# A change to a kernel

A Trainium2 kernel in raw Bass. Each change is traced through the code before it is run; then its result is given, and at the end why.

## The inputs

From the reference program:

~~~python
D_MODEL = 1024
BATCH = 1
SEQ = 512
DEPTH = 1
GLA_HEADS = 4
GLA_QK = D_MODEL // 2
GLA_V = D_MODEL
GLA_DK = GLA_QK // GLA_HEADS
GLA_DV = GLA_V // GLA_HEADS
GLA_LOWRANK = 16
GLA_LOGIT_NORM = 16.0
HGRN_EXPAND = 128
HGRN_HEADS = D_MODEL // HGRN_EXPAND
HGRN_K = D_MODEL
HGRN_V = D_MODEL
HGRN_DV = HGRN_V // HGRN_HEADS
D_FF = ((8 * D_MODEL // 3 + 255) // 256) * 256
CONV_W = 3
CHUNK = 64
EPS = 1e-6
IN_SIZES = (GLA_QK, GLA_QK, GLA_V, GLA_V, GLA_LOWRANK,
            HGRN_K, HGRN_K, HGRN_V, HGRN_V, D_MODEL, D_MODEL)
D_IN = sum(IN_SIZES)
kernel_name = "hybrid_gla_hgrn2_convffn_adaln"
_drawn_inputs = setup_inputs
def setup_inputs(seed: int = 0) -> dict:
    key = jax.random.key(seed)
    ks = jax.random.split(key, 20)
    def nrm(k, shape, scale):
        return jax.random.normal(k, shape, jnp.float32) * scale
    return {
        "x": nrm(ks[0], (BATCH, SEQ, D_MODEL), 1.0),
        "c": nrm(ks[1], (BATCH, D_MODEL), 1.0),
        "w_ada": nrm(ks[2], (DEPTH, D_MODEL, 6 * D_MODEL), 0.5 * D_MODEL ** -0.5),
        "b_ada": nrm(ks[3], (DEPTH, 6 * D_MODEL), 0.02),
        "norm_mix_w": 1.0 + nrm(ks[4], (DEPTH, D_MODEL), 0.02),
        "w_in": nrm(ks[5], (DEPTH, D_MODEL, D_IN), D_MODEL ** -0.5),
        "w_gk2": nrm(ks[6], (DEPTH, GLA_LOWRANK, GLA_QK), GLA_LOWRANK ** -0.5),
        "b_gk2": nrm(ks[7], (DEPTH, GLA_QK), 0.1),
        "gla_norm_w": 1.0 + nrm(ks[8], (DEPTH, GLA_DV), 0.02),
        "hgrn_lb": nrm(ks[9], (DEPTH + 1, HGRN_K), 0.1),
        "hgrn_norm_w": 1.0 + nrm(ks[10], (DEPTH, HGRN_DV), 0.02),
        "w_out": nrm(ks[11], (DEPTH, D_MODEL, D_MODEL), D_MODEL ** -0.5),
        "norm_ffn_w": 1.0 + nrm(ks[12], (DEPTH, D_MODEL), 0.02),
        "w_up": nrm(ks[13], (DEPTH, D_MODEL, 2 * D_FF), D_MODEL ** -0.5),
        "conv_w": nrm(ks[14], (DEPTH, CONV_W, 2 * D_FF), CONV_W ** -0.5),
        "conv_b": nrm(ks[15], (DEPTH, 2 * D_FF), 0.02),
        "w_down": nrm(ks[16], (DEPTH, D_FF, D_MODEL), D_FF ** -0.5),
        "final_norm_w": 1.0 + nrm(ks[17], (D_MODEL,), 0.02),
    }
def setup_inputs(seed=0):
    import zlib
    import numpy as np
    out = dict(_drawn_inputs(seed))
    spreads = {}
    factors = {'b_ada': 2.736,
     'norm_mix_w': 8.0,
     'w_gk2': 2.728,
     'b_gk2': 8.0,
     'gla_norm_w': 27.145,
     'hgrn_lb': 8.0,
     'hgrn_norm_w': 22.985,
     'norm_ffn_w': 22.748,
     'conv_b': 21.99,
     'final_norm_w': 8.503}
    for name, (base, spread) in spreads.items():
        noise = np.random.default_rng([zlib.crc32(name.encode()), seed]).standard_normal(out[name].shape)
        drawn = base * np.exp(spread * noise) if base else spread * noise
        out[name] = __import__('jax').numpy.asarray(drawn.astype(out[name].dtype))
    for name, factor in factors.items():
        out[name] = (out[name] * factor).astype(out[name].dtype)
    return out
~~~

## The kernel

This version passes the check below. Parts that the changes do not touch are left out, as marked.

~~~python
from contextlib import ExitStack
import concourse.bass as bass
from concourse import mybir
F32 = mybir.dt.float32
F32R = mybir.dt.float32r
BF16 = mybir.dt.bfloat16
U32 = mybir.dt.uint32
ALU = mybir.AluOpType
ACT = mybir.ActivationFunctionType
P = 128
D = 1024
T = 512
KT = D // P
TT = T // P
CHUNK = 64
NCH = T // CHUNK
# ... lines 17 to 38 left out
U_DOWN = U_UP + 2 * FT
U_END = U_DOWN + FT
RING, RAW = 6, 3
AHEAD = 4
LAST = 18
S_A, S_HQ, S_B = 8, 12, 14
N_ACT, N_DVE = 16, 10
B_PROJ, B_MISC, B_STATE, B_O = 0, 2, 4, 6
V_BANKS = (0, 1, 4, 5)
OUT_BANKS = (0, 1, 4, 5)
TAKE_AFTER = (0, 1, 3, 5)
MISC_Z = 2
# ... lines 51 to 57 stand in the diff
V_TAP0, V_TAP1, V_TAP2 = 128, 172, 256
PIECES = KT // 2
SUMS_AFTER = {(0, 0): 1, (1, 2): 2, (3, 2): 3}
TURN_AFTER = {(0, 1): 1, (1, 3): 2, (3, 3): 3}
def slot(u):
    return u % RING
def raw_slot(u):
    return (u - AHEAD) % RAW
def raw_count(u):
    return (u - AHEAD) // RAW + 1
def act_count(n):
    return n + 1 if n < S_HQ else n - 1
# ... lines 70 to 89 left out
def build(nc, x, c, w_ada, b_ada, norm_mix_w, w_in, w_gk2, b_gk2, gla_norm_w, hgrn_lb, hgrn_norm_w,
          w_out, norm_ffn_w, w_up, conv_w, conv_b, w_down, final_norm_w, out):
    ctx = ExitStack()
    with ctx:
        def sem(name):
            return ctx.enter_context(nc.semaphore(name))
# ... lines 96 to 101 left out
        w_hi = sb("w_hi", [P, RING, KT, P], F32R)
        w_lo = sb("w_lo", [P, RING, KT, P], F32R)
        h_hi = sb("h_hi", [P, KT, T], F32R)
        h_lo = sb("h_lo", [P, KT, T], F32R)
        vecs = sb("vecs", [P, 3 * P])
        ada = sb("ada", [P, 48])
        ident = sb("ident", [P, P])
        ones = sb("ones", [P, P])
        cols = sb("cols", [P, 64])
        eps_c, one_c = cols[:, 0:1], cols[:, 1:2]
        c_act = cols[:, 2:10]
        a_mix = cols[:, 10:18]
# ... lines 114 to 120 stand in the diff
        lrT = sb("lrT", [P, T])
        gk2 = sb("gk2", [P, T])
        gk2_g = sb("gk2_g", [P, P])
        scan_mask = sb("scan_mask", [P, T], BF16)
        causal = sb("causal", [P, P])
        init = ExitStack()
        si = sbuf(init)
        xT = si("xT", [P, KT, T])
        rows = si("rows", [P, 3, P])
        c_row = si("c_row", [KT, P])
        c_rep = si("c_rep", [P, KT, 32])
# ... lines 132 to 141 left out
        sm = sbuf(mix)
        merged = sm("merged", [P, KT, T])
        ada_w = sm("ada_w", [P, 2, D])
        ada_acc = sm("ada_acc", [P, D])
        v = sm("v", [P, TT, 4 * P])
        qs = sm("qs", [P, 2, T])
        ks = sm("ks", [P, 2, T])
        qe = sm("qe", [P, 2, T])
        kp = sm("kp", [P, 2, T])
        bcum = sm("bcum", [P, 2, T])
        d_ref = sm("d_ref", [P, 2, T])
        d_last = sm("d_last", [P, 2, T])
        lg = sm("lg", [P, 2, T])
# ... lines 155 to 163 stand in the diff
        rms = sm("rms", [P, 3 * TT])
        rn = sm("rn", [P, 3 * TT])
        gnw_b = sm("gnw_b", [P, 2 * P])
        hnw_b = sm("hnw_b", [P, P])
        mix.close()
        sf = sbuf(ctx)
        prod = sf("prod", [P, FT, T])
        hres = sf("hres", [P, KT, T])
        hres_tok = sf("hres_tok", [P, TT, D])
        conv = sf("conv", [P, 6, T])
        n_tmp = sf("n_tmp", [P, 2, T])
# ... lines 175 to 181 left out
        ps = ctx.enter_context(nc.psum_tensor("ps", [P, 8, T], F32))
# ... lines 183 to 198 left out
        mask_made = sem("mask_made")
# ... lines 200 to 227 left out
        taken_act = sem("taken_act")
        taken_dve = sem("taken_dve")
        ada_used = sem("ada_used")
        ada_made = sem("ada_made")
        gk2_made = sem("gk2_made")
        z_done = sem("z_done")
        z_made = sem("z_made")
        soft_step = sem("soft_step")
        ln_made = sem("ln_made")
        sig_made = sem("sig_made")
        la_made = sem("la_made")
# ... lines 239 to 244 stand in the diff
        kT_made = sem("kT_made")
        scored = sem("scored")
        sT_made = sem("sT_made")
        u_done = sem("u_done")
        state_made = sem("state_made")
        o_done = sem("o_done")
        sq_made = sem("sq_made")
        rn_made = sem("rn_made")
        nw_in = sem("nw_in")
        nw_made = sem("nw_made")
        sides_made = sem("sides_made")
        gated = sem("gated")
        rms_made = sem("rms_made")
        y_made = sem("y_made")
# ... lines 259 to 288 left out
        fin_weighed = sem("fin_weighed")
        fin_made = sem("fin_made")
        fin_last_act = sem("fin_last_act")
        fin_last_dve = sem("fin_last_dve")
        def unit_view(w):
            return w[0].rearrange("(k p) c -> p k c", p=P)
        win_v, wout_v, wup_v, wada_v = map(unit_view, (w_in, w_out, w_up, w_ada))
        wdown_v = w_down[0].rearrange("(f p) n -> f p n", p=P)
        def prod_wait(eng, g, n):
            m, gg = (n - 2, g) if n >= 2 else (n - 2 + NU, g - 1)
            if m < S_A:
# ... lines 300 to 308 stand in the diff
            sp.dma_start(c_row[:], c[0].rearrange("(r p) -> r p", p=P)).then_inc(c_in, 16)
            for t in range(TT):
                sp.dma_start(x_tok[:, t], x[0, t * P:(t + 1) * P, :]).then_inc(x_in[t], 16)
            for i in range(PIECES):
                if i >= 2:
                    sp.wait_ge(ada0_summed, i - 1)
                for a in range(2):
                    c0 = a * D + 2 * i * P
                    sp.dma_start(ada_w0[:, i % 2, :, a], wada_v[:, :, c0:c0 + 2 * P]).then_inc(ada0_in[i], 16)
                for a in range(2):
                    c0 = VALUES[2 * a][0]
# ... lines 320 to 326 left out
            def ada_loads(g, ms):
                for m in ms:
# ... lines 329 to 332 left out
                    sp.dma_start(ada_w[:, m % 2], wada_v[:, m, bass.ds(g * D + 2 * D, D)]
                                 ).then_inc(ada_in[m % 2], 16)
            def group_loads(g, first):
                for n in range(NU):
# ... lines 337 to 339 left out
                    if first and n == S_A:
                        sp.dma_start(gnw_b[:], gla_norm_w.to_broadcast([P, 2 * P])).then_inc(nw_in, 16)
                        sp.dma_start(hnw_b[:], hgrn_norm_w.to_broadcast([P, P])).then_inc(nw_in, 16)
                    if not (first and n < AHEAD):
                        load(u, win_v[:, :, bass.ds(g * step + c0, P)],
# ... lines 345 to 354 left out
            for j in range(KT):
                load(U_OUT + j, wout_v[:, :, j * P:(j + 1) * P], U_OUT + j - RAW + 1)
                if j == 5:
# ... lines 358 to 362 left out
                    sp.dma_start(fw_b[:], final_norm_w.rearrange("(a d) -> a d", a=1).to_broadcast([P, D])
                                 ).then_inc(fw_in, 16)
                if j == 7:
                    sp.wait_ge(gf_saved, 16)
                    sp.dma_start(gf_b[:], gf_dram.rearrange("(a d) -> a d", a=1).to_broadcast([P, D])
                                 ).then_inc(gf_in, 16)
            with sp.Fori(0, 7) as r:
                for m in range(6):
                    u = U_UP + m
                    load(u, wup_v[:, :, bass.ds(r * 3 * P + (m // 2) * P + (m % 2) * D_FF, P)],
# ... lines 373 to 376 left out
            with sp.Fori(0, 3) as r:
                for m in range(6):
                    u = U_DOWN + m
                    load(u, wdown_v[bass.ds(r * 6 + m, 1)].rearrange("a p n -> (a p) n"), r * 6 + u - RAW + 1)
# ... lines 381 to 386 left out
            for half, made in ((1, fin_last_dve), (0, fin_last_act)):
                sp.wait_ge(made, 1)
                d = slice(half * T, (half + 1) * T)
                sp.dma_start(out[0, (TT - 1) * P:T, d], prod[:, 4 + 2 * (TT - 1) + half]).then_inc(out_done, 16)
            sp.wait_ge(out_done, 16 * (TT + 1))
        @block.gpsimd
        def _(pool):
# ... lines 394 to 397 left out
                               pattern=[[-1, P]], channel_multiplier=1).then_inc(const_made, 1)
            pool.memset(w_lr[:], 0.0).then_inc(w_lr_zero, 1)
            pool.memset(gk2[:], 0.0).then_inc(gk2_zero, 1)
            pool.wait_ge(w_lr_zero, 1)
            pool.dma_start(w_lr[:, :, 0:LOWRANK], win_v[:, :, GLR:GLR + LOWRANK]).then_inc(w_lr_in, 16)
            pool.wait_ge(gk2_zero, 1)
            for j in range(4):
                pool.dma_start(gk2[32 * j:32 * j + LOWRANK, :], w_gk2[0]).then_inc(gk2_in, 16)
            pool.memset(scan_mask[:], 1.0).then_inc(mask_made, 1)
            pool.memset(causal[:], 1.0).then_inc(mask_made, 1)
            pool.wait_ge(mask_made, 2)
# ... lines 409 to 416 stand in the diff
                s = h % 2
# ... lines 418 to 423 stand in the diff
                pool.wait_ge(taken_act, g * N_ACT + act_count(n))
                pool.tensor_tensor(sg[:, j % 2, 0:2 * P], sg[:, j % 2, 0:2 * P], sg[:, j % 2, 2 * P:T], ALU.mult
                                   ).then_inc(sides_made, 1)
                pool.wait_ge(taken_dve, g * N_DVE + dve_count(n))
                pool.wait_ge(sides_made, g * 2 * TT + j + 1)
                pool.tensor_tensor(gate[:, j], gate[:, j], sg[:, j % 2, 0:2 * P], ALU.mult).then_inc(gated, 1)
            def both(g, t):
                pool.wait_ge(y_made, g * 3 * TT + TT + 2 * t + 2)
                pool.tensor_tensor(gate[:, t], gate[:, t], gate[:, TT + t], ALU.add).then_inc(summed, 1)
            def group(g, first):
                pool.wait_ge(taken_act, g * N_ACT + act_count(4 if first else 0))
# ... lines 435 to 450 left out
            with pool.Fori(0, 7) as r:
                for q in range(3):
                    pool.wait_ge(gate_made, r * 3 + q + 1)
                    pool.wait_ge(conv_made, r * 6 + 2 * q + 2)
                    pool.tensor_tensor(prod[:, bass.ds(r * 3 + q, 1), :].rearrange("p a t -> p (a t)"),
                                       conv[:, 2 * q], conv[:, 2 * q + 1], ALU.mult).then_inc(prod_made, 1)
            pool.wait_ge(gate_made, 22)
            pool.wait_ge(conv_made, 44)
            pool.tensor_tensor(prod[:, 21], conv[:, 0], conv[:, 1], ALU.mult).then_inc(prod_made, 1)
        @block.scalar
        def _(act):
# ... lines 462 to 473 left out
            def row(dst, src, n):
                act.dma_start(rows[dst % P:dst % P + n, dst // P, :], src).then_inc(rows_in, 16)
# ... lines 476 to 484 left out
            act.activation(cols[:, 62:63], one_c, ACT.Sigmoid).then_inc(start_act, 1)
            act.wait_ge(c_turned, 1)
            act.activation(c_act, ps[:, 1, 0:KT], ACT.Sigmoid).then_inc(start_act, 1)
            act.activation(cols[:, 61:62], one_c, ACT.Sqrt).then_inc(start_act, 1)
# ... lines 489 to 529 left out
            def exps(g, h, inv):
                s = h % 2
                act.wait_ge(d_made, g * 6 + 2 * h + 2)
                if h == 2:
                    act.wait_ge(o_done, g * 3 + 1)
                else:
                    act.wait_ge(o_done, g * 3)
                act.activation(kp[:, s], d_last[:, s], ACT.Exp, scale=-inv).then_inc(exp_made, 1)
                act.activation(decay[:, h], bcum[:, s, CHUNK - 1::CHUNK], ACT.Exp, scale=inv).then_inc(exp_made, 1)
                act.activation(ks[:, s], d_ref[:, s], ACT.Exp, scale=-inv).then_inc(exp_made, 1)
                act.activation(qs[:, s], d_ref[:, s], ACT.Exp, scale=inv).then_inc(exp_made, 1)
                act.activation(qe[:, s], bcum[:, s], ACT.Exp, scale=inv).then_inc(exp_made, 1)
# ... lines 542 to 548 left out
            def take_kT(g, h):
                act.wait_ge(turned, g * 3 + h + 1)
                act.wait_ge(u_done, g * 3 + (1 if h == 2 else 0))
                act.activation(kT[:, h % 2].rearrange("p t c -> p (t c)"), ps[:, MISC_T[h]], ACT.Copy
                               ).then_inc(kT_made, 1)
            def gla_rms(g):
                act.wait_ge(o_done, g * 3 + 1)
# ... lines 556 to 561 left out
            def hgrn_rms(g):
                for i in range(2 * TT):
                    w, t = i // TT, i % TT
                    if t == 0:
                        act.wait_ge(o_done, g * 3 + 2 + w)
# ... lines 567 to 570 left out
                act.activation(cols[:, 62:63], one_c, ACT.Sigmoid)
            def root(g, i, a, b, dv):
                act.wait_ge(sq_made, g * 12 + b)
                act.wait_ge(y_made, g * 12)
                act.activation(rn[:, a:b], rms[:, a:b], ACT.Ln, bias=eps_c, scale=SCALE2 / dv).then_inc(rms_made, 1)
                act.wait_ge(rms_made, g * 2 + i + 1)
                act.activation(rn[:, a:b], rn[:, a:b], ACT.Exp, scale=-0.5).then_inc(rn_made, 1)
            def take_merged(g):
                act.wait_ge(xT_out, 16)
                act.wait_ge(mt_done, g * TT + TT)
                for i in range(2):
                    act.activation(merged[:, bass.ds(g * 2 + i, 1), :].rearrange("p a t -> p (a t)"),
                                   ps[:, B_STATE + i], ACT.Copy).then_inc(merged_made, 1)
# ... lines 584 to 591 left out
            def group(g, first, last):
                v0 = 0 if first else 2
                q0 = 4 if first else 0
                for n in range(NU):
# ... lines 596 to 599 left out
                    if n == 8:
                        for i in range(2):
                            act.wait_ge(sig_made, g * 4 + i + 1)
                            act.activation(lg[:, i], lg[:, i], ACT.Ln, bias=lb[:, bass.ds(g * 2 + i, 1)],
                                           scale=omlb[:, bass.ds(g * 2 + i, 1)]).then_inc(ln_made, 1)
# ... lines 605 to 626 left out
                    elif n == q0:
                        act.wait_ge(qq_made, g * 6)
                        act.activation(qry[:, 1], bank, ACT.Copy).then_inc(taken_act, 1)
                    elif n == q0 + 1:
                        act.wait_ge(kk_made, g * 6)
                        act.activation(key[:, 1], bank, ACT.Copy).then_inc(taken_act, 1)
                    elif n in (6, 7):
# ... lines 634 to 637 left out
                        else:
                            act.wait_ge(kk_made, g * 6 + 2)
                        act.activation(lg[:, i], bank, ACT.Sigmoid).then_inc(sig_made, 1)
                        act.activation(key[:, i], bank, ACT.Sigmoid, scale=-1.0).then_inc(taken_act, 1)
                    elif S_HQ <= n < S_B:
                        act.wait_ge(qq_made, g * 6 + 2)
# ... lines 644 to 661 left out
            for k in (6, 7):
                act.activation(h_hi[:, k], ps[:, B_STATE + k - 6], ACT.Copy).then_inc(m_hi_made, 1)
            split_hi(U_OUT + 4, 16 * raw_count(U_OUT + 4), U_OUT)
            split_hi(U_OUT + 5, 16 * raw_count(U_OUT + 5), U_OUT)
            act.activation(cols[:, 62:63], one_c, ACT.Ln).then_inc(start_act, 1)
# ... lines 667 to 685 left out
            def conv_unit(r, m):
# ... lines 687 to 691 left out
                act.activation(conv[:, m], ps[:, m], ACT.Identity, bias=vecs[:, bass.ds(ch + V_CONVB, 1)],
                               scale=vecs[:, bass.ds(ch + V_TAP2, 1)]).then_inc(conv_a, 1)
# ... lines 694 to 706 left out
            def prod_hi(r, f, free, dst=None):
                act.wait_ge(prod_made, r * 6 + f + 1)
                act.wait_ge(proj_done, free)
                act.activation(dst if dst is not None else h_hi[:, f % 6], prod[:, bass.ds(r * 6 + f, 1), :].rearrange("p a t -> p (a t)"),
# ... lines 711 to 730 left out
            act.activation(cols[:, 62:63], one_c, ACT.Sqrt).then_inc(start_act, 1)
            for t in range(TT):
                for half in range(2):
                    act.wait_ge(fin_step, 4 * t + 2 * half + 2)
                    act.activation(prod[:, half], hres_tok[:, t, half * T:(half + 1) * T], ACT.Square,
                                   accum_out=fss[:, 2 * t + half:2 * t + half + 1]).then_inc(fsq_made, 1)
# ... lines 737 to 749 left out
        def _(dve):
# ... lines 751 to 757 left out
            dve.memset(cols[:, 0:1], EPS).then_inc(cols_made, 1)
            dve.memset(cols[:, 1:2], 1.0).then_inc(cols_made, 1)
            dve.memset(qscale, float(SCALE2) ** 0.5).then_inc(cols_made, 1)
            dve.wait_ge(start_act, 2)
            dve.tensor_tensor(c_act, ps[:, 1, 0:KT], c_act, ALU.mult).then_inc(start_dve, 1)
            dve.wait_ge(start_dve, 1)
            dve.tensor_copy(c_rep[:], c_act.unsqueeze(2).to_broadcast([P, KT, 32])).then_inc(c_rep_made, 1)
            def ada0_finish(i):
# ... lines 766 to 773 left out
                dve.scalar_tensor_tensor(out=a_mix[:, k0:k0 + 2], in0=ada[:, 8 + k0:10 + k0], scalar=1.0,
                                         in1=vecs[:, V_NMIX + k0:V_NMIX + k0 + 2],
                                         op0=ALU.add, op1=ALU.mult).then_inc(ada0_made, 1)
                dve.wait_ge(ada0_made, 2 * i + 2)
            def x_scaled(k):
# ... lines 779 to 781 left out
                dve.scalar_tensor_tensor(out=xs[:, k % 2], in0=xT[:, k], scalar=a_mix[:, k:k + 1], in1=rb[:],
                                         op0=ALU.mult, op1=ALU.mult).then_inc(xs_made, 1)
# ... lines 784 to 793 left out
            for t in range(TT):
                if t == TT - 1:
                    dve.wait_ge(start_act, 7)
                    dve.tensor_scalar(rst, ssq, 1.0 / D, EPS, ALU.mult, ALU.add).then_inc(start_dve, 1)
# ... lines 798 to 803 left out
            for t in range(TT):
                dve.tensor_scalar(h_full[:, 7, t * P:(t + 1) * P], ident[:], rst[:, t:t + 1], None,
                                  ALU.mult).then_inc(rdiag_made, 1)
# ... lines 807 to 836 left out
            dve.tensor_tensor(lb, lbt[:, 1], lbt[:, 4], ALU.mult).then_inc(start_dve, 1)
            dve.wait_ge(start_dve, 9)
            dve.tensor_scalar(omlb, lb, -1.0, 1.0, ALU.mult, ALU.add).then_inc(start_dve, 1)
            dve.wait_ge(gk2_in, 4 * 16)
            def decays(g, h, b):
                b3 = bcum[:, b].rearrange("p (c t) -> p c t", t=CHUNK)
                if h:
                    dve.wait_ge(ln_made, g * 2 + h)
                dve.wait_ge(exp_made, g * 15 + (0, 0, 5)[h])
                src = lg[:, max(h - 1, 0)]
                dve.tensor_tensor_scan(bcum[:, b], scan_mask[:], src, 0.0, ALU.mult, ALU.add).then_inc(scan_made, 1)
                dve.wait_ge(scan_made, g * 3 + h + 1)
                for dst, at in ((d_last, CHUNK - 1), (d_ref, CHUNK // 2 - 1)):
                    dve.tensor_tensor(dst[:, b].rearrange("p (c t) -> p c t", t=CHUNK), b3,
                                      b3[:, :, at:at + 1].to_broadcast([P, NCH, CHUNK]),
# ... lines 852 to 866 stand in the diff
                dve.wait_ge(sT_made, g * 3 + h)
                dve.memset(cols[:, 63:64], 0.0)
                dve.copy_predicated(sT[:, h % 2], causal[:].bitcast(U32).unsqueeze(1).to_broadcast([P, TT, P]),
                                    ps[:, MISC_S[h]].rearrange("p (t i) -> p t i", i=P)).then_inc(sT_made, 1)
            def states(g, w):
# ... lines 872 to 887 stand in the diff
                dve.wait_ge(sig_made, g * 4 + 2 + i + 1)
                dve.tensor_tensor(qry[:, i], ps[:, B_PROJ + (U_MIX + S_HQ + i) % 2], qry[:, i], ALU.mult
                                  ).then_inc(taken_dve, 1)
            def weigh(g, n):
                dve.wait_ge(taken_act, g * N_ACT + act_count(n))
                bank = ps[:, B_PROJ + (U_MIX + n) % 2, 0:2 * P]
                if n < S_HQ:
                    dve.wait_ge(mt_done, g * TT)
                    ins = dve.tensor_tensor(gate[:, n - S_A], bank, gnw_b[:], ALU.mult)
                else:
                    dve.wait_ge(summed, g * TT)
                    ins = dve.tensor_tensor(gate[:, TT + n - S_B].rearrange("p (a b) -> p a b", b=P),
                                            bank.rearrange("p (a b) -> p a b", b=P),
                                            hnw_b[:].unsqueeze(1).to_broadcast([P, 2, P]), ALU.mult)
                ins.then_inc(taken_dve, 1)
            def gla_y(g, t):
                dve.wait_ge(rn_made, g * 2 + 1)
                dve.wait_ge(gated, g * 2 * TT + t + 1)
                dve.scalar_tensor_tensor(out=gate[:, t], in0=ps[:, B_O + t // 2, (t % 2) * 2 * P:(t % 2 + 1) * 2 * P],
                                         scalar=rn[:, t:t + 1], in1=gate[:, t], op0=ALU.mult, op1=ALU.mult
                                         ).then_inc(y_made, 1)
            def hgrn_y(g, t):
                dve.wait_ge(rn_made, g * 2 + 2)
                dve.wait_ge(gated, g * 2 * TT + TT + t + 1)
                for w in range(2):
                    i = TT * (w + 1) + t
                    part = gate[:, TT + t, w * P:(w + 1) * P]
                    dve.scalar_tensor_tensor(out=part, in0=ps[:, O_B[t], w * P:(w + 1) * P], scalar=rn[:, i:i + 1],
                                             in1=part, op0=ALU.mult, op1=ALU.mult).then_inc(y_made, 1)
            def ada_rows(g, m):
                dve.wait_ge(ada_in[m % 2], (g * 4 + m // 2 + 1) * 16)
                if m == 0:
                    dve.wait_ge(ada_summed, g)
                    ins = dve.tensor_scalar(ada_acc[:], ada_w[:, 0], c_act[:, 0:1], None, ALU.mult)
                else:
                    dve.wait_ge(ada_used, g * KT + m)
                    ins = dve.scalar_tensor_tensor(out=ada_acc[:], in0=ada_w[:, m % 2], scalar=c_act[:, m:m + 1],
                                                   in1=ada_acc[:], op0=ALU.mult, op1=ALU.add)
                ins.then_inc(ada_used, 1)
            def gla_z(g):
                dve.wait_ge(z_done, g + 1)
                dve.tensor_scalar(lg[:, 0], ps[:, MISC_Z], vecs[:, bass.ds(g + V_BGK, 1)], None, ALU.add
                                  ).then_inc(z_made, 1)
            def gla_decays(g):
                dve.wait_ge(soft_step, g * 3 + 3)
                dve.scalar_tensor_tensor(out=lg[:, 0], in0=lg[:, 0], scalar=0.0, in1=lg[:, 1],
                                         op0=ALU.min, op1=ALU.subtract).then_inc(la_made, 1)
                dve.wait_ge(la_made, g + 1)
                decays(g, 0, 0)
            def merged_lo_late(a, b, count):
                dve.wait_ge(m_hi_made, count)
                dve.tensor_tensor(h_lo[:, a:b, EARLY:T], merged[:, a:b, EARLY:T],
                                  h_hi[:, a:b, EARLY:T].bitcast(F32), ALU.subtract).then_inc(m_lo_made, 1)
            def group(g, first, last):
                if not first:
# ... lines 943 to 949 stand in the diff
                    if n == (4 if first else 3):
# ... lines 951 to 958 stand in the diff
                    for m in (HI_AT_FIRST if first else HI_AT).get(n, ()):
                        split_lo(U_MIX + m, g * NU + U_MIX + m + 1)
                        if m == 2 and not first:
                            hgrn_y(g - 1, TT - 1)
                    if first and n == 7:
                        dve.wait_ge(nw_in, 32)
                        for w_b in (gnw_b, hnw_b):
                            dve.tensor_scalar(w_b[:], w_b[:], qscale, None, ALU.mult).then_inc(nw_made, 1)
                        dve.wait_ge(nw_made, 2)
                    if n == (6 if first else 5):
                        dve.wait_ge(taken_act, g * N_ACT + act_count(5 if first else 1))
                        times_k(g, 0)
                    if n == 8:
                        mask_scores(g, 0)
                    if n == 9:
                        decays(g, 1, 1)
                    if n == 10:
                        decays(g, 2, 0)
                    if n == 11:
# ... lines 978 to 983 stand in the diff
                    rows_at = ADA_ROWS_FIRST if first else ADA_ROWS
                    if n in rows_at:
                        ada_rows(g, rows_at.index(n))
                    if n == 17:
                        dve.wait_ge(ada_summed, g + 1)
                        dve.tensor_tensor(ada[:, bass.ds(g * 8 + 16, 8)], ps[:, B_STATE + 1, 3 * P:3 * P + 8],
                                          vecs[:, bass.ds(g * 8 + V_BADA + 16, 8)], ALU.add).then_inc(ada_made, 1)
                    if last and n == NU - 1:
                        for k in range(6):
                            dve.wait_ge(m_hi_made, k + 1)
                            dve.tensor_tensor(h_lo[:, k, 0:EARLY], merged[:, k, 0:EARLY],
# ... lines 995 to 1011 left out
            for k in (6, 7):
                dve.wait_ge(m_hi_made, k + 3)
                dve.tensor_tensor(h_lo[:, k], ps[:, B_STATE + k - 6], h_hi[:, k].bitcast(F32), ALU.subtract
# ... lines 1015 to 1018 left out
            dve.scalar_tensor_tensor(out=a_ffn, in0=ada[:, 32:40], scalar=1.0, in1=vecs[:, V_NFFN:V_NFFN + 8],
                                     op0=ALU.add, op1=ALU.mult).then_inc(a_ffn_made, 1)
# ... lines 1021 to 1025 left out
            for j in range(KT):
                dve.wait_ge(proj_done, U_OUT + max(j, 1) + 1)
                dve.scalar_tensor_tensor(out=hres[:, j], in0=ps[:, OUT_BANKS[j % 4]],
                                         scalar=ada[:, 16 + j:17 + j], in1=hres[:, j],
                                         op0=ALU.mult, op1=ALU.add).then_inc(hres_made, 1)
# ... lines 1031 to 1038 left out
            def n_scaled(k):
                if k >= 2:
                    dve.wait_ge(n_lo_made, k - 1)
                dve.tensor_tensor(n_tmp[:, k % 2], prod[:, KT + k], rn2[:], ALU.mult).then_inc(n_made, 1)
# ... lines 1043 to 1054 left out
            def taps(r, m, b, end):
                ch = r * 3 + (m // 2) + (m % 2) * FT if end is None else end + (m % 2) * FT
                dve.wait_ge(conv_a, r * 6 + b + 1)
                dve.scalar_tensor_tensor(out=conv[:, m, 1:T], in0=ps[:, m, 0:T - 1],
                                         scalar=vecs[:, bass.ds(ch + V_TAP1, 1)], in1=conv[:, m, 1:T],
                                         op0=ALU.mult, op1=ALU.add).then_inc(conv_b_, 1)
                dve.wait_ge(conv_b_, r * 6 + b + 1)
                dve.scalar_tensor_tensor(out=conv[:, m, 2:T], in0=ps[:, m, 0:T - 2],
                                         scalar=vecs[:, bass.ds(ch + V_TAP0, 1)], in1=conv[:, m, 2:T],
                                         op0=ALU.mult, op1=ALU.add).then_inc(conv_made, 1)
# ... lines 1065 to 1073 left out
            def prod_lo(r, f, lo=None, hi=None):
# ... lines 1075 to 1077 left out
                dve.tensor_tensor(lo, prod[:, bass.ds(r * 6 + f, 1), :].rearrange("p a t -> p (a t)"),
# ... lines 1079 to 1095 left out
            for t in range(TT):
                for half in range(2):
                    d = slice(half * T, (half + 1) * T)
                    y = prod[:, 2 + half]
                    i = 4 * t + 2 * half
                    dve.wait_ge(y_done, 2 * t + half + 1)
                    dve.tensor_tensor(y, ps[:, 2 * t + half], gf_b[:, d], ALU.mult).then_inc(fin_step, 1)
# ... lines 1103 to 1105 left out
                    dve.tensor_tensor(prod[:, 4 + 2 * t + half], hres_tok[:, t, d], fw_b[:, d], ALU.mult
# ... lines 1107 to 1114 left out
            dve.tensor_scalar(prod[:, 5 + 2 * t], prod[:, 5 + 2 * t], frs[:, t:t + 1], None, ALU.mult
                              ).then_inc(fin_last_dve, 1)
        @block.tensor
        def _(pe):
            def three(dst, pairs, start=True, stop=True):
                n = len(pairs)
                for i, ((a_hi, a_lo), (b_hi, b_lo)) in enumerate(pairs):
                    pe.matmul(dst, a_hi, b_hi, start=start and i == 0, stop=False)
                    pe.matmul(dst, a_hi, b_lo, start=False, stop=False)
                    last = pe.matmul(dst, a_lo, b_hi, start=False, stop=stop and i == n - 1)
# ... lines 1125 to 1132 left out
            for t in range(TT):
                pe.wait_ge(x_in[t], 16)
                for half in range(2):
                    if t >= 2:
                        pe.wait_ge(xT_made_dve if half else xT_made_act, t - 1)
                    for k in range(4):
                        j = 4 * half + k
                        last = pe.transpose(ps[:, 2 + (2 * t + half) % 4, k * P:(k + 1) * P],
# ... lines 1141 to 1167 left out
            def low_rank_part(half):
                for k in range(4 * half, 4 * half + 4):
                    pe.wait_ge(h_full_made, k + 1)
                    j = 32 * (k % 4)
                    last = pe.matmul(ps[j:j + 32, B_MISC], w_lr[:, k], h_full[:, k], start=half == 0, stop=half == 1)
# ... lines 1173 to 1176 left out
            for k in range(KT):
                pe.wait_ge(lo_made, k // 2 + 1)
                pe.wait_ge(h_lo_made, k + 1)
                for t in range(TT):
# ... lines 1181 to 1183 left out
                    tok = slice(t * P, (t + 1) * P)
                    last = three(ps[:, V_BANKS[t]].rearrange("p (a b) -> p a b", b=P),
                                 [((h_hi[:, k, tok], h_lo[:, k, tok]), (w_hi[:, 0:4, k], w_lo[:, 0:4, k]))],
                                 start=k == 0, stop=k == KT - 1)
                    if k == KT - 1:
                        last.then_inc(proj_done, 1)
                    if (k, t) in SUMS_AFTER:
                        ada0_sums(SUMS_AFTER[k, t])
                    if (k, t) in TURN_AFTER:
                        ada0_turn(TURN_AFTER[k, t])
            def turn(g, h):
                pe.wait_ge(kk_made, g * 6 + 2 * h + 1)
                for t in range(TT):
                    last = pe.transpose(ps[:, MISC_T[h], t * P:(t + 1) * P], kp[:, h % 2, t * P:(t + 1) * P], ident[:])
# ... lines 1198 to 1257 stand in the diff
                    for i in range(2):
                        last = pe.transpose(ps[:, B_STATE + i, t * P:(t + 1) * P], gate[:, t, i * P:(i + 1) * P], ident[:])
                    last.then_inc(mt_done, 1)
            def low_rank(g):
                pe.wait_ge(gk2_made, g + 1)
                pe.wait_ge(lr_taken, 1)
                pe.wait_ge(sT_made, g * 3)
                pe.wait_ge(y_made, g * 12)
                pe.matmul(ps[:, MISC_Z], gk2_g[:], lrT[:], start=True, stop=True).then_inc(z_done, 1)
            def group(g, first):
                quads = (S_A, S_B) if first else (2, S_A, S_B)
                for n in range(NU):
# ... lines 1270 to 1284 left out
                    if quad:
                        tok = slice((n - quad[0]) * P, (n - quad[0] + 1) * P)
                        last = three(ps[:, bank].rearrange("p (a b) -> p a b", b=P),
                                     [((h_hi[:, k, tok], h_lo[:, k, tok]), (w_hi[:, 2:6, k], w_lo[:, 2:6, k]))
                                      for k in range(KT)])
                    else:
                        last = unit(u, bank)
                    last.then_inc(proj_done, 1)
                    if n == 1 and not first:
                        low_rank(g)
                        merged_turn(g - 1)
                    if n == 7:
                        pe.wait_ge(z_made, g + 1)
# ... lines 1298 to 1304 stand in the diff
                        pe.wait_ge(kT_made, g * 3 + 1)
# ... lines 1306 to 1315 stand in the diff
                        score(g, 2)
                    if n == 15:
# ... lines 1318 to 1324 stand in the diff
                        last.then_inc(ada_summed, 1)
            group(0, True)
            with pe.Fori(1, GROUPS) as g:
                group(g, False)
            def interleaved(u0, banks, ready, counts, between):
                pe.wait_ge(lo_made, u0 + len(banks))
                for k in range(KT):
                    if k in (2, 4):
                        between(k)
                    pe.wait_ge(ready, counts[k])
                    for i, bank in enumerate(banks):
# ... lines 1336 to 1348 left out
            def token_major(t):
                if t == 0:
                    pe.wait_ge(y_made, 12 * GROUPS)
# ... lines 1352 to 1381 left out
            def down(a_hi, a_lo, u, t, half, start=False, stop=False):
                s = slot(u)
                tok = slice(t * P, (t + 1) * P)
                cols_ = slice(4 * half, 4 * half + 4)
                return three(ps[:, 2 * t + half].rearrange("p (a b) -> p a b", b=P),
# ... lines 1387 to 1392 left out
            for t in (3, 1, 2, 0):
                if t == 0:
                    pe.wait_ge(conv_made, 2 * FT)
                for half in range(2):
                    last = down(p0_hi, p0_lo, U_DOWN, t, half, start=True)
            last.then_inc(proj_done, 1)
            def down_unit(r, m):
                pe.wait_ge(lo_made, r * 6 + U_DOWN + m + 1)
                pe.wait_ge(p_lo_made, r * 6 + m + 1)
                for t in range(TT):
                    for half in range(2):
                        last = down(h_hi[:, m % 6], h_lo[:, m % 6], U_DOWN + m, t, half)
# ... lines 1405 to 1412 left out
            for t in range(TT):
                for half in range(2):
                    for f in range(LAST, FT):
                        last = down(h_hi[:, f % 6], h_lo[:, f % 6], U_DOWN + f, t, half, stop=f == FT - 1)
# ... lines 1417 to 1419 left out
def kernel(**inputs):
# ... lines 1421 to 1425 left out
    for name in _INS:
        a = np.ascontiguousarray(inputs[name])
        arrays[f"in_{name}_dram"] = a
        args.append(nc.dram_tensor(f"in_{name}_dram", a.shape, mybir.dt.from_np(a.dtype), kind="ExternalInput").ap())
# ... lines 1430 to 1433 left out
~~~

## The check

Each version is built for the chip and then run in the instruction-level simulator with its race detector on. The run must end, and the outputs must be finite and agree with the reference within bounds. A version can fail by a data race, a semaphore race, a deadlock, NaN or inf, wrong values, a read of memory that it has not written, or a refusal by the build. The simulator fills memory that was never written with NaN and refuses most reads of bytes that still belong to an earlier tile.

## Change 1, to the kernel above

~~~diff
--- before.py
+++ after.py
@@ -51,7 +51,7 @@
 MISC_T = (2, 2, 3)
 MISC_S = (3, 3, 2)
 O_B = (6, 7, 2, 3)
-GROUP_STATES = 3 * 7
+GROUP_STATES = 3 * (TT - 1)
 EARLY = 3 * P
 M_LO = (7, 7, 8, 8, 8, 8, 9, 10)
 V_BADA, V_NMIX, V_NFFN, V_CONVB, V_LB, V_BGK = 0, 48, 56, 64, 108, 124
@@ -114,7 +114,8 @@
         lb, omlb = cols[:, 18:26], cols[:, 26:34]
         a_ffn = cols[:, 34:42]
         ssq, rst = cols[:, 45:49], cols[:, 49:53]
-        qscale = cols[:, 53:54]
+        decay2 = cols[:, 42:54].rearrange("p (h t) -> p h t", t=TT)
+        qscale = cols[:, 58:59]
         frs = cols[:, 54:58]
         fss = sb("fss", [P, 2 * TT])
         lbt = sb("lbt", [P, 5, KT])
@@ -155,9 +156,11 @@
         key = sm("key", [P, 2, T])
         qry = sm("qry", [P, 2, T])
         decay = sm("decay", [P, 3, NCH])
+        kx = sm("kx", [P, 2, TT, CHUNK])
+        qx = sm("qx", [P, 2, TT, CHUNK])
         kT = sm("kT", [P, 2, TT, P])
         sT = sm("sT", [P, 2, TT, P])
-        state = sm("state", [P, NCH - 1, 2 * P])
+        state = sm("state", [P, TT - 1, 2 * P])
         gate = sm("gate", [P, 2 * TT, 2 * P])
         sg = sm("sg", [P, 2, T])
         squares = sm("squares", [P, T])
@@ -239,6 +242,8 @@
         scan_made = sem("scan_made")
         d_made = sem("d_made")
         exp_made = sem("exp_made")
+        kd_made = sem("kd_made")
+        qd_made = sem("qd_made")
         kk_made = sem("kk_made")
         qq_made = sem("qq_made")
         turned = sem("turned")
@@ -300,9 +305,14 @@
                 eng.wait_ge(taken_act, gg * N_ACT + act_count(m))
             else:
                 eng.wait_ge(taken_dve, gg * N_DVE + dve_count(m))
-        def gla_u(i):
-            a = ((i // 2) % 2) * 2 * P
-            return ps[:, B_STATE + i % 2 + 2 * (i // 4), a:a + 2 * P]
+        def u_of(w, t):
+            if w == 0:
+                return ps[:, B_STATE + t // 2, (t % 2) * 2 * P:(t % 2 + 1) * 2 * P]
+            return ps[:, B_STATE + w - 1, t * P:(t + 1) * P]
+        def by_chunk(ap, odd):
+            return ap.rearrange("p (t c i) -> p t c i", c=2, i=CHUNK)[:, :, odd]
+        def one_per_chunk(h, odd):
+            return decay[:, h].rearrange("p (t c) -> p t c", c=2)[:, :, odd:odd + 1].to_broadcast([P, TT, CHUNK])
         block = ctx.enter_context(nc.Block())
         @block.sync
         def _(sp):
@@ -409,8 +419,6 @@
             pool.memset(scan_mask[:].rearrange("p (c t) -> p c t", t=CHUNK)[:, :, 0:1], 0.0).then_inc(mask_made, 1)
             pool.affine_select(out=causal[:], in_=causal[:], compare_op=ALU.is_ge, fill=0.0, base=0,
                                pattern=[[1, P]], channel_multiplier=-1).then_inc(mask_made, 1)
-            pool.wait_ge(mask_made, 4)
-            pool.memset(causal[0:CHUNK, CHUNK:P], 0.0).then_inc(mask_made, 1)
             pool.wait_ge(proj_done, 1)
             pool.memset(sT[:], 0.0).then_inc(mask_made, 1)
             def times_q(g, h, q):
@@ -418,6 +426,10 @@
                 pool.wait_ge(exp_made, g * 15 + 5 * h + 4)
                 pool.tensor_tensor(qs[:, s], qs[:, s], q, ALU.mult).then_inc(qq_made, 1)
                 pool.wait_ge(exp_made, g * 15 + 5 * h + 5)
+                pool.tensor_tensor(qx[:, s], by_chunk(qe[:, s], 1), by_chunk(q, 1), ALU.mult).then_inc(qd_made, 1)
+                pool.tensor_tensor(by_chunk(qe[:, s], 1), by_chunk(qe[:, s], 1), one_per_chunk(h, 0), ALU.mult
+                                   ).then_inc(qd_made, 1)
+                pool.wait_ge(qd_made, g * 6 + 2 * h + 2)
                 pool.tensor_tensor(qe[:, s], qe[:, s], q, ALU.mult).then_inc(qq_made, 1)
             def gate_mul(g, j):
                 n = S_A + j if j < TT else S_B + j - TT
@@ -852,15 +864,26 @@
                                       ALU.subtract).then_inc(d_made, 1)
             def times_k(g, h):
                 s = h % 2
-                for i, e in enumerate((kp, ks)):
-                    dve.wait_ge(exp_made, g * 15 + 5 * h + (1, 3)[i])
+                def with_key(dst, e, view):
                     if h == 0:
-                        ins = dve.tensor_tensor(e[:, s], e[:, s], key[:, 1], ALU.mult)
-                    else:
-                        ins = dve.scalar_tensor_tensor(out=e[:, s], in0=key[:, h - 1],
-                                                       scalar=omlb[:, bass.ds(g * 2 + (h - 1), 1)], in1=e[:, s],
-                                                       op0=ALU.mult, op1=ALU.mult)
-                    ins.then_inc(kk_made, 1)
+                        return dve.tensor_tensor(dst, e, view(key[:, 1]), ALU.mult)
+                    return dve.scalar_tensor_tensor(out=dst, in0=view(key[:, h - 1]),
+                                                    scalar=omlb[:, bass.ds(g * 2 + (h - 1), 1)], in1=e,
+                                                    op0=ALU.mult, op1=ALU.mult)
+                def first_half(ap):
+                    return by_chunk(ap, 0)
+                def whole(ap):
+                    return ap
+                dve.wait_ge(exp_made, g * 15 + 5 * h + 2)
+                d = decay[:, h].rearrange("p (t c) -> p t c", c=2)
+                with_key(kx[:, s], first_half(kp[:, s]), first_half).then_inc(kd_made, 1)
+                dve.tensor_tensor(decay2[:, h], d[:, :, 0], d[:, :, 1], ALU.mult).then_inc(kd_made, 1)
+                dve.tensor_tensor(first_half(kp[:, s]), first_half(kp[:, s]), one_per_chunk(h, 1), ALU.mult
+                                  ).then_inc(kd_made, 1)
+                dve.wait_ge(kd_made, g * 9 + 3 * h + 3)
+                with_key(kp[:, s], kp[:, s], whole).then_inc(kk_made, 1)
+                dve.wait_ge(exp_made, g * 15 + 5 * h + 3)
+                with_key(ks[:, s], ks[:, s], whole).then_inc(kk_made, 1)
             def mask_scores(g, h):
                 dve.wait_ge(scored, g * 3 + h + 1)
                 dve.wait_ge(o_done, g * 3 + (1 if h == 2 else 0))
@@ -872,16 +895,14 @@
                 dve.wait_ge(o_done, g * 3 + (1 if w else 0))
                 dv = 2 * P if w == 0 else P
                 side = slice((w == 2) * P, (w == 2) * P + dv)
-                for i in range(NCH - 1):
-                    if i == 0:
+                for t in range(TT - 1):
+                    if t == 0:
                         dve.wait_ge(u_done, g * 3 + w + 1)
-                    u = gla_u(i) if w == 0 else ps[:, B_STATE + i % 2, (i // 2) * P:(i // 2 + 1) * P]
-                    if i == 0:
-                        ins = dve.tensor_copy(state[:, 0, side], u)
+                        ins = dve.tensor_copy(state[:, 0, side], u_of(w, 0))
                     else:
-                        dve.wait_ge(state_made, g * GROUP_STATES + 7 * w + i)
-                        ins = dve.scalar_tensor_tensor(out=state[:, i, side], in0=state[:, i - 1, side],
-                                                       scalar=decay[:, w, i:i + 1], in1=u,
+                        dve.wait_ge(state_made, g * GROUP_STATES + (TT - 1) * w + t)
+                        ins = dve.scalar_tensor_tensor(out=state[:, t, side], in0=state[:, t - 1, side],
+                                                       scalar=decay2[:, w, t:t + 1], in1=u_of(w, t),
                                                        op0=ALU.mult, op1=ALU.add)
                     ins.then_inc(state_made, 1)
             def silu(g, i):
@@ -943,7 +964,7 @@
                     dve.wait_ge(z_done, g)
                 dve.tensor_copy(gk2_g[:], gk2[:, bass.ds(g * P, P)]).then_inc(gk2_made, 1)
                 if first:
-                    dve.wait_ge(mask_made, 6)
+                    dve.wait_ge(mask_made, 5)
                 for n in range(NU):
                     if n == (4 if first else 2):
                         gla_z(g)
@@ -951,8 +972,6 @@
                         gla_decays(g)
                     if n == 9:
                         states(g, 0)
-                    if n == 13:
-                        states(g, 1)
                     if n == 15:
                         mask_scores(g, 1)
                         mask_scores(g, 2)
@@ -978,6 +997,7 @@
                         times_k(g, 1)
                         times_k(g, 2)
                     if n == 14:
+                        states(g, 1)
                         states(g, 2)
                         for t in range(TT):
                             gla_y(g, t)
@@ -1198,60 +1218,48 @@
                 last.then_inc(turned, 1)
             def score(g, h):
                 pe.wait_ge(kk_made, g * 6 + 2 * h + 2)
-                pe.wait_ge(qq_made, g * 6 + 2 * h + 1)
+                pe.wait_ge(qq_made, g * 6 + 2 * h + 2)
                 half = CHUNK // 2
                 for t in range(TT):
                     for j in range(0, P, half):
                         i = slice(t * P + j, t * P + (j // CHUNK + 1) * CHUNK)
                         last = pe.matmul(ps[j:j + half, MISC_S[h], i], ks[:, h % 2, t * P + j:t * P + j + half],
                                          qs[:, h % 2, i], start=True, stop=True)
+                    for j in range(0, CHUNK, half):
+                        last = pe.matmul(ps[j:j + half, MISC_S[h], t * P + CHUNK:(t + 1) * P],
+                                         kx[:, h % 2, t, j:j + half], qx[:, h % 2, t], start=True, stop=True)
                 last.then_inc(scored, 1)
-            def chunk_states(g, w):
-                pe.wait_ge(kT_made, g * 3 + w + 1)
-                if w == 0:
+            def tile_states(g, ws):
+                pe.wait_ge(kT_made, g * 3 + ws[-1] + 1)
+                pe.wait_ge(state_made, g * GROUP_STATES + (TT - 1) * ws[0])
+                if ws[0] == 0:
                     pe.wait_ge(merged_made, g * 2)
-                    pe.wait_ge(y_made, g * 12)
-                pe.wait_ge(state_made, g * GROUP_STATES + 7 * w)
-                for i in range(NCH - 1):
-                    rows_ = slice(CHUNK * (i % 2), CHUNK * (i % 2) + CHUNK)
-                    if w == 0:
-                        u, dv = gla_u(i), slice(0, 2 * P)
-                    else:
-                        u, dv = ps[:, B_STATE + i % 2, (i // 2) * P:(i // 2 + 1) * P], slice((w + 1) * P, (w + 2) * P)
-                    last = pe.matmul(u, kT[rows_, w % 2, i // 2], v[rows_, i // 2, dv], start=True, stop=True)
-                last.then_inc(u_done, 1)
+                for w in ws:
+                    dv = slice(0, 2 * P) if w == 0 else slice((w + 1) * P, (w + 2) * P)
+                    for t in range(TT - 1):
+                        last = pe.matmul(u_of(w, t), kT[:, w % 2, t], v[:, t, dv], start=True, stop=True)
+                    last.then_inc(u_done, 1)
             def outputs(g, hs):
                 h = hs[-1]
                 pe.wait_ge(sT_made, g * 3 + h + 1)
                 pe.wait_ge(qq_made, g * 6 + 2 * h + 2)
-                pe.wait_ge(state_made, g * GROUP_STATES + 7 * (h + 1))
-                pe.wait_ge(y_made, g * 12 + (TT if hs[0] else 0))
-                rounds = [[(0, 0), (0, 2)], [(0, 1), (0, 3)]] if hs[0] == 0 else [[(h, t) for t in range(TT)] for h in (1, 2)]
-                for pairs in rounds:
-                    parts = []
-                    for h, t in pairs:
+                pe.wait_ge(state_made, g * GROUP_STATES + (TT - 1) * (h + 1))
+                pe.wait_ge(y_made, g * 12 + (TT if h else 0))
+                for h in hs:
+                    for t in range(TT):
                         if h == 0:
                             o = ps[:, B_O + t // 2, (t % 2) * 2 * P:(t % 2 + 1) * 2 * P]
                             dv, side = slice(0, 2 * P), slice(0, 2 * P)
                         else:
                             o = ps[:, O_B[t], (h - 1) * P:h * P]
                             dv, side = slice((h + 1) * P, (h + 2) * P), slice((h - 1) * P, h * P)
-                        if t == 0:
-                            for a in (0, CHUNK):
-                                pe.matmul(o[a:a + CHUNK], sT[:, h % 2, 0, a:a + CHUNK], v[:, 0, dv],
-                                          start=True, stop=a == 0)
-                        else:
-                            pe.matmul(o, sT[:, h % 2, t], v[:, t, dv], start=True, stop=False)
-                        parts.append((h, t, o, side))
-                    for h, t, o, side in parts:
-                        for i in (2 * t, 2 * t + 1):
-                            if i:
-                                last = pe.matmul(o[(i % 2) * CHUNK:(i % 2 + 1) * CHUNK],
-                                                 qe[:, h % 2, i * CHUNK:(i + 1) * CHUNK],
-                                                 state[:, i - 1, side], start=False, stop=True)
+                        last = pe.matmul(o, sT[:, h % 2, t], v[:, t, dv], start=True, stop=t == 0)
+                        if t:
+                            last = pe.matmul(o, qe[:, h % 2, t * P:(t + 1) * P], state[:, t - 1, side],
+                                             start=False, stop=True)
                 last.then_inc(o_done, len(hs))
             def merged_turn(g):
-                pe.wait_ge(state_made, g * GROUP_STATES + 21)
+                pe.wait_ge(state_made, (g + 1) * GROUP_STATES)
                 pe.wait_ge(ada_made, g + 1)
                 for t in range(TT):
                     pe.wait_ge(summed, g * TT + t + 1)
@@ -1298,7 +1306,7 @@
                         turn(g, 0)
                         score(g, 0)
                     if n == 8:
-                        chunk_states(g, 0)
+                        tile_states(g, (0,))
                     if n == 10:
                         outputs(g, (0,))
                     if n == 11:
@@ -1306,10 +1314,8 @@
                         turn(g, 1)
                         pe.wait_ge(sT_made, g * 3 + 1)
                         turn(g, 2)
-                    if n == 12:
-                        chunk_states(g, 1)
                     if n == 13:
-                        chunk_states(g, 2)
+                        tile_states(g, (1, 2))
                     if n == 14:
                         pe.wait_ge(kT_made, g * 3 + 3)
                         score(g, 1)
@@ -1318,7 +1324,7 @@
                         outputs(g, (1, 2))
                     if n == 16:
                         pe.wait_ge(ada_used, g * KT + KT)
-                        pe.wait_ge(state_made, g * GROUP_STATES + 21)
+                        pe.wait_ge(state_made, (g + 1) * GROUP_STATES)
                         for m in range(KT):
                             last = pe.matmul(ps[:, B_STATE + 1, 3 * P + m:3 * P + m + 1], ada_acc[:, m * P:(m + 1) * P],
                                              ones[:, 0:1], start=True, stop=True)
~~~

### Trace

1. The hunks in order.
 - `GROUP_STATES` goes from 21 to 9.
 - `decay2` is `cols[:, 42:54]`; `qscale` moves to column 58.
 - `kx`, `qx` are new; `state` shrinks from 7 slots to 3.
 - Semaphores `kd_made`, `qd_made` are new.
 - `gla_u` becomes `u_of` (banks 4, 5); helpers `by_chunk` and `one_per_chunk` are added.
 - Pool loses the wait for 4 and one memset of `causal`.
 - `times_q` writes `qx` and rescales `qe`.
 - `times_k` writes `kx`, `decay2` and rescales `kp`.
 - `states` makes 3 steps; DVE waits for `mask_made` 5; `states(g, 1)` moves from n=13 to n=14.
 - `score` adds a cross block and waits for one more `qq_made`.
 - `tile_states` replaces `chunk_states`; `outputs` works on whole tiles; `merged_turn` and the n=16 wait use the new count.

2. Space and addresses. `kx` and `qx` take 2·4·64·4 = 2048 bytes each, 4096 in all. `state` falls from 7·256·4 = 7168 to 3072, also 4096. The net is zero, so `gate` and everything after it keep their offsets. Only `kT`, `sT` and the start of `state` move up by 4096. Does the early write of `sT` now land on live init data? Counting the `sm` buffers from their start, `sT` moves from 82016 to 86112. Its memset stands behind `pool.wait_ge(proj_done, 1)`, reached after k=7, t=0 of the V projection, hence after `h_lo_made` 8 and after all sums and turns (the last at k=3). The order of the init buffers and the call of `low_rank_part(1)` are left out, so nothing printed shows a conflict. The FFN buffers over this range, `conv` and `n_tmp`, come much later.

3. Columns. `decay2` covers 42..53, which overlaps `ssq` and `rst` (45..52). Are those still live? `rst` is read by `dve.tensor_scalar(h_full[:, 7, ...], ident[:], rst[:, t:t + 1], ...)`, which feeds the h that the projection needs. `decay2` is first written by the same DVE in `times_k(0, 0)` at n=6. `qscale`, read at n=7, is now outside at 58, beside `frs` 54..57 and below columns 61, 62 and 63. The printed uses do not collide.

4. Mask count. The increments are the memset of `scan_mask` 1, the memset of `causal` 2, the reset of the scan mask 3, `affine_select` 4, the memset of `sT` 5. `dve.wait_ge(mask_made, 5)` matches. The removed wait for 4 guarded only the removed memset of `causal`.

5. The algebra. `kp` starts as exp(b_last − b) and `qe` as exp(b), both within 64-step chunks. `kx` is key·exp(b_last − b) on the even chunk and `qx` is q·exp(b) on the odd chunk; their product is the decay from a key of chunk 0 to a query of chunk 1. The even half of `kp` is multiplied by the odd chunk's decay, which carries it to the end of the tile. The odd half of `qe` is multiplied by the even chunk's decay, which carries it from the start of the tile. `decay2` is the product of both. The recursion `state[t] = state[t-1]*decay2[t] + u[t]`, with tile t using `state[t-1]`, is then right; every factor follows the existing exponent forms.

6. `times_k` by hand. It waits for `exp_made` 15g+5h+2, so `kp` and `decay` are ready. The later whole multiply, which rewrites all of `kp`, stands behind `kd_made` ≥ 9g+3h+3. With h=0, 1, 2 the waits are 3, 6, 9 in group 0, and 12 comes first in group 1. After that wait `kx` and `decay2` have completed too, so `kk_made` publishes `kx` to PE. `ks` waits for +3, its own exponent. Shapes: `by_chunk(kp[:, s], 0)` is [128,4,64], equal to `kx[:, s]`; `decay2[:, h]` is [128,4], equal to `d[:, :, 0]`.

7. `times_q` by hand. The wait +5 covers `qe`, and therefore `decay` (+2). Two increments per call give 6 per group, and the wait 6g+2h+2 fits. Could the Pool cores disagree? The Trainium skill's GPSIMD page warns about reading partitions that a different core wrote in the preceding instruction. Every operand here keeps its partition, and the read-after-write has the wait. `qq_made` +2 comes after it, so `score` sees finished `qx`.

8. Reuse of `kx` and `qx`. `times_k(g, 2)` overwrites `kx[:, 0]` at n=11; DVE passed `scored` ≥ 3g+1 in `mask_scores(g, 0)` at n=8. For the next group, `mask_scores(g, 2)` at n=15 has waited for 3g+3. Pool's `qx[:, 0]` for h=2 needs `exps(g, 2)`, behind `o_done` 3g+1; `outputs` needs `sT_made`, which needs `scored`. For h=0, 1 of the next group ACT waits for `o_done` 3g+3. Rewrites of `decay[:, h]`, `key` and `qry` lie behind `o_done`, `kk_made` and `qq_made` values that follow the new reads.

9. Score coverage. In tile t rows 0..31 get columns 0..63, rows 32..63 get 32..63, rows 64..95 get 64..127 and rows 96..127 get 96..127. The cross block adds columns 64..127 for rows 0..63. Does `causal` now select an unwritten element? It is 1 for column ≥ row: row 40 needs 40..127 and has 32..127; row 100 needs 100..127 and has 96..127. All are written. The `start=True` of the cross block clears only bits, and no score accumulates. Outputs start at partitions 0 and 32.

10. PSUM for states. w=0 uses bank 4 (t=0, 1) and bank 5 (t=2); w=1 uses bank 4 and w=2 bank 5, columns 0..383. The ada sums use bank 5 columns 384..391. The dropped `y_made` wait guarded banks 6 and 7, which `u_of` never touches; `outputs` still waits for `y_made` 12g. `tile_states(g, (1, 2))` waits for `state_made` 9g+3, so DVE has left both banks. While DVE reads w=1 from bank 4, PE may write w=2 only into bank 5: no shared bank. `kT_made` 3g+3 covers both operands.

11. Counts. `state_made` takes 3 per w: waits 9g+t, 9g+3+t, 9g+6+t for t=1, 2; `outputs` waits for 9g+3 and 9g+9; `merged_turn(g - 1)` waits for 9g. `u_done` rises by 1, then 2, giving 3 per group; `states(g, 2)` waits for 3g+3.

12. Accumulation in `outputs`. Could `start=True` of t=1 in bank 6 erase the open sum of t=0? The Trainium skill's PSUM page says it clears the bits of the whole bank. The loop finishes each tile's one or two matmuls before the next starts, so no sum is open.

13. Cycles. The later `qq_made` wait needs only `qe`, issued by ACT directly after `qs`, with no wait between. At n=13 PE needs `kT_made` 3g+3, the same value as the old `chunk_states(g, 2)`. DVE's `states(g, 1)` at n=14 waits for work issued at PE n=13, and `states(g, 2)` already needed that. `outputs(g, (1, 2))` at n=15 comes after both. No new cycle appears.

14. No fault was found. The riskiest access is the `kx` and `qx` pair with the in-place rescale; the whole multiplies after it stand behind `dve.wait_ge(kd_made, g * 9 + 3 * h + 3)` and the `qd_made` wait, and PE's read of `qx` behind `pe.wait_ge(qq_made, g * 6 + 2 * h + 2)`. What remains is the shifted `sT` over init buffers whose order is left out. The forecast is a pass.

Verdict before the run: it passes the check (chance of passing: 87 in 100).

### Result

The version passed the check.

## Why change 1 passed

A near version failed with a data race:

~~~text
PsumBankConflict: PSUM bank conflict (core 0): Activation READ(ps) and the earlier PE WRITE(ps) both use PSUM bank 6, partitions 0-31, and nothing orders them: the earlier instruction is PE instruction #673 and engine Activation is only synchronized with PE instructions through #672.
Prior Instruction I-4330 :  PE Matmult out=[dt.float32@ps_set+3200:[[4096, 128], [1, 128]]] in=[dt.float32@v_set+384:[[2048, 128], [1, 128]], dt.float32@sT_set:[[1024, 128], [1, 128]]] start_tensor_calc=True stop_tensor_calc=True tile_size=(128, 128) tile_position=(0, 0) 
[cut]
~~~

From that version to this one:

~~~diff
--- before.py
+++ after.py
@@ -1258,5 +1258,5 @@
                             last = pe.matmul(o, qe[:, h % 2, t * P:(t + 1) * P], state[:, t - 1, side],
                                              start=False, stop=True)
-                    last.then_inc(o_done, 1)
+                last.then_inc(o_done, len(hs))
             def merged_turn(g):
                 pe.wait_ge(state_made, (g + 1) * GROUP_STATES)
~~~

The place that could most easily break is the new loop in `outputs`. With `hs` = (1, 2), both heads write the same four banks, `O_B = (6, 7, 2, 3)`: h=1 columns 0 to 127, h=2 columns 128 to 255. ACT waits in `hgrn_rms` for `o_done` at `g * 3 + 2 + w`. With `last.then_inc(o_done, len(hs))` after the loop over `hs`, the count goes from 3g+1 to 3g+3 at the last h=2 matmul, so the w=0 wait also covers every h=2 write.

The near version ran `last.then_inc(o_done, 1)` per head. After h=1 the count was 3g+2, which released ACT while PE began h=2. The message fits: `ps_set+3200` is 6·512 + 128, bank 6 at h=2's first column; `v_set+384` is h=2's slice of `v` at t=0; ACT was synchronized only through #672, and #673 is this matmul. The reading instruction is not named and its line is left out; the read in `hgrn_rms` is likely. The columns are disjoint, so the deciding rule is the bank: the message reports it, and the Trainium skill's PSUM page says two engines collide in one bank and quadrant even at different addresses.

On a chip. No chip run of this version is shown, and a pass in the simulator leaves that open.

The trace in hindsight. The forecast was right. Steps 10 to 12 carried most of it: banks, counts and open sums in the state and output matmuls were traced with numbers that recount correctly. The trace did not test `o_done` against `hgrn_rms`: step 12 asked only about cleared bits in a shared bank, not about ACT reading it between two heads, and step 14 named the `kx` and `qx` pair as riskiest. Step 2 rested on the left-out order of the init buffers for the moved `sT`; the pass settles that doubt for the simulator.

To carry over. When a loop over heads writes different columns of the same PSUM banks and quadrants, and no later head's write waits for the reader, check that the semaphore value that releases a reader on another engine comes after the last head's write to those banks, not after the reader's own columns.
